# A change to a kernel

A Trainium2 kernel in raw Bass for eight cores. Each change is traced through the code before it is run; then its result is given, and at the end why.

## The inputs

From the reference program:

~~~python
D_MODEL = 1024
BATCH = 1
SEQ = 1024
DEPTH = 1
HEAD_DIM = 64
NSA_HEADS = 8
NSA_KV = 2
SWA_HEADS = 8
SWA_KV = 2
SWA_WINDOW = 128
NSA_CMP_LEN = 32
NSA_CMP_STRIDE = 16
NSA_CMP_HIDDEN = 4 * HEAD_DIM
NSA_SEL_LEN = 64
NSA_TOP_N = 16
NSA_WINDOW = 512
BLOCK_Q = 128
SEL_Q_BLOCK = 64
D_FF = 4 * D_MODEL
LN_EPS = 1e-5
NEG_INF = -1e30
FORCE_SCORE = 1e9
NSA_Q = NSA_HEADS * HEAD_DIM
NSA_KVW = NSA_KV * HEAD_DIM
SWA_Q = SWA_HEADS * HEAD_DIM
SWA_KVW = SWA_KV * HEAD_DIM
IN_SIZES = (NSA_Q, NSA_KVW, NSA_KVW, NSA_KVW, NSA_KVW, NSA_KVW, NSA_KVW, 3 * NSA_HEADS, SWA_Q, SWA_KVW, SWA_KVW, D_MODEL, D_MODEL)
IN_COLS = sum(IN_SIZES)
kernel_name = "nsa_swa_sink_hybrid_deepnorm"
_drawn_inputs = setup_inputs
def setup_inputs(seed: int = 0) -> dict:
    key = jax.random.key(seed)
    ks = jax.random.split(key, 18)
    beta = (8.0 * DEPTH) ** -0.25
    def nrm(k, shape, scale):
        return jax.random.normal(k, shape, jnp.float32) * scale
    return {
        "x": nrm(ks[0], (BATCH, SEQ, D_MODEL), 1.0),
        "w_in": nrm(ks[1], (DEPTH, D_MODEL, IN_COLS), D_MODEL ** -0.5),
        "cmp_pos_k": nrm(ks[2], (DEPTH, NSA_CMP_LEN, HEAD_DIM), 0.02),
        "cmp_w1_k": nrm(ks[3], (DEPTH, NSA_CMP_LEN, HEAD_DIM, NSA_CMP_HIDDEN), (NSA_CMP_LEN * HEAD_DIM) ** -0.5),
        "cmp_w2_k": nrm(ks[4], (DEPTH, NSA_CMP_HIDDEN, HEAD_DIM), NSA_CMP_HIDDEN ** -0.5),
        "cmp_pos_v": nrm(ks[5], (DEPTH, NSA_CMP_LEN, HEAD_DIM), 0.02),
        "cmp_w1_v": nrm(ks[6], (DEPTH, NSA_CMP_LEN, HEAD_DIM, NSA_CMP_HIDDEN), (NSA_CMP_LEN * HEAD_DIM) ** -0.5),
        "cmp_w2_v": nrm(ks[7], (DEPTH, NSA_CMP_HIDDEN, HEAD_DIM), NSA_CMP_HIDDEN ** -0.5),
        "sink_logits": nrm(ks[8], (DEPTH, SWA_HEADS), 0.5),
        "w_branch_a": nrm(ks[9], (DEPTH, NSA_Q, D_MODEL), beta * NSA_Q ** -0.5),
        "w_branch_b": nrm(ks[10], (DEPTH, SWA_Q, D_MODEL), beta * SWA_Q ** -0.5),
        "w_out": nrm(ks[11], (DEPTH, D_MODEL, D_MODEL), beta * D_MODEL ** -0.5),
        "ln1_g": 1.0 + nrm(ks[12], (DEPTH, D_MODEL), 0.02),
        "ln1_b": nrm(ks[13], (DEPTH, D_MODEL), 0.02),
        "w_up": nrm(ks[14], (DEPTH, D_MODEL, D_FF), D_MODEL ** -0.5),
        "w_down": nrm(ks[15], (DEPTH, D_FF, D_MODEL), beta * D_FF ** -0.5),
        "ln2_g": 1.0 + nrm(ks[16], (DEPTH, D_MODEL), 0.02),
        "ln2_b": nrm(ks[17], (DEPTH, D_MODEL), 0.02),
    }
def setup_inputs(seed=0):
    import zlib
    import numpy as np
    out = dict(_drawn_inputs(seed))
    spreads = {}
    factors = {'cmp_pos_k': 8.0,
     'cmp_w1_k': 8.0,
     'cmp_w2_k': 7.933,
     'cmp_pos_v': 8.0,
     'cmp_w1_v': 3.642,
     'sink_logits': 8.0,
     'ln1_g': 2.774,
     'ln2_g': 8.172,
     'ln2_b': 8.219,
     'ln1_b': 6.667}
    for name, (base, spread) in spreads.items():
        noise = np.random.default_rng([zlib.crc32(name.encode()), seed]).standard_normal(out[name].shape)
        drawn = base * np.exp(spread * noise) if base else spread * noise
        out[name] = __import__('jax').numpy.asarray(drawn.astype(out[name].dtype))
    for name, factor in factors.items():
        out[name] = (out[name] * factor).astype(out[name].dtype)
    return out
~~~

## The kernel

This version passes the check below. Parts that the changes do not touch are left out, as marked.

~~~python
from contextlib import ExitStack
import numpy as np
import concourse.bass as bass
from concourse import mybir
F32 = mybir.dt.float32
F32R = mybir.dt.float32r
ALU = mybir.AluOpType
ACT = mybir.ActivationFunctionType
CORES = 8
P = 128
SEQ = 1024
D_MODEL = 1024
HEAD_DIM = 64
HEADS = 8
KV = 2
R = HEADS // KV
CMP_LEN = 32
CMP_STRIDE = 16
CMP_HIDDEN = 4 * HEAD_DIM
# ... lines 20 to 25 left out
BRANCHES = 3
HALF = 512
KT = D_MODEL // P
KB = SEQ // P
OWN = SEQ - P
CB = SEQ // CMP_STRIDE
CT = CMP_LEN * HEAD_DIM // P
# ... lines 33 to 37 left out
HT = HALF // P
QUARTER = HALF // 2
QT = QUARTER // P
SUM_PARTS = [slice(0, HALF), slice(HALF, HALF + QUARTER), slice(HALF + QUARTER, D_MODEL)]
QUARTERS = [slice(q, q + QUARTER) for q in range(0, D_MODEL, QUARTER)]
X_PARTS = [(0, slice(0, HALF)), (0, slice(HALF, SEQ))] + [(k, slice(0, SEQ)) for k in range(1, KT)]
# ... lines 44 to 60 left out
UNITS = ([(f"kv{i}", 2, 2 * P) for i in range(KT // 2)] + [("kb", KT, P)]
# ... lines 62 to 69 left out
U = {name: n for n, (name, _, _) in enumerate(UNITS)}
INPUT_READ = U["ks"]
LATE = U["branch0"]
LAST = len(UNITS) - 1
QUERIES_AT = 194
# ... lines 75 to 82 stand in the diff
    for n in members:
        usable = [s for s, place in enumerate(places) if place[1] <= n <= place[2]]
        slot = min(usable, key=lambda s: (holder.get(s, -1), s))
        slots[n] = slot
        before[n] = holder.get(slot)
        uses[n] = count.get(slot, 0)
# ... lines 89 to 93 left out
RAW_SLOT, RAW_BEFORE, RAW_USE = ring(RAW_RING, range(len(UNITS)))
HI_SLOT, HI_BEFORE, _ = ring(HI_RING, SPLIT)
def attention_units():
    units, seg, block = [], 0, 0
    for kind, g in (("swa", 0), ("swa", 1), ("slc", 0), ("wc", 0), ("slc", 1), ("wc", 1)):
# ... lines 99 to 113 left out
T_BANKS = (4, 5)
OUT_BANK, GATE_BANK = 6, 7
# ... lines 116 to 123 stand in the diff
PARTS = [(u, r) for u in ATT for r in range(R)]
TURNED_BEFORE = [0, 0, 0, ATT[1]["block0"] + len(ATT[1]["blocks"])] + [u["block0"] + len(u["blocks"]) for u in ATT[2:4]]
def attention_order():
    keys = [sum(n for _, _, n, _ in u["row"]) for u, _ in PARTS]
    work = {"project_kw": [6.4], "project_ks": [5.2] * 2,
            "scores": [0.08 * (len(u["row"]) - 1) + 2 * (n + 64 * (len(u["row"]) - 1)) / 2400 for (u, _), n in zip(PARTS, keys)], "maxima": [0.1 * len(u["row"]) + n / 960 for (u, _), n in zip(PARTS, keys)],
            "exp": [0.28 * len(u["row"]) + n / 1200 for (u, _), n in zip(PARTS, keys)], "sums": [0.07] * len(PARTS),
            "scale": [0.18 * len(u["row"]) + n / 1000 for (u, _), n in zip(PARTS, keys)],
            "turn": [0.43] * BLOCKS, "high": [0.48] * BLOCKS, "low": [0.6] * BLOCKS, "weigh": [0.43] * BLOCKS,
            "out_part": [0.48] * len(STEP_END), "out": [0.7] * len(STEP_END),
            "o_high": [0.27] * len(STEP_END), "o_low": [0.34] * len(STEP_END),
# ... lines 135 to 141 stand in the diff
    engines = {"pe": ("project_kw", "project_ks", "gelu_turn", "compress", "turn", "weigh", "scores", "piece", "branch_b", "branch_a"),
# ... lines 143 to 149 stand in the diff
    def handover(producer, engine):
# ... lines 151 to 166 stand in the diff
        if kind in ("scores", "maxima", "exp", "sums", "scale"):
            u, r = PARTS[n]
            first_slc = u["number"] == KV
            return {"scores": {"maxima": n if n == KV * R else n - 1, "piece": HIDDEN_PIECES, "ks_low": 4 * KV if first_slc else 0,
# ... lines 171 to 173 left out
        if kind in ("turn", "high", "low", "weigh"):
# ... lines 175 to 179 left out
        gate = n - HIDDEN_PIECES
        return {"project_kw": lambda: {"piece": HIDDEN_PIECES, **split(U["kw"], 1)},
# ... lines 182 to 184 left out
                "ks_high": lambda: {"project_ks": n // (2 * KV) + 1},
                "ks_low": lambda: {"ks_high": 2 * KV * (n // (2 * KV) + 1)},
                "kw_high": lambda: {"project_kw": 1}, "kw_low": lambda: {"kw_high": 1},
                "hidden_out": lambda: {"piece": HIDDEN_PIECES}, "gelu_cube": lambda: {"hidden_out": 1},
                "gelu_tanh": lambda: {"gelu_cube": 1}, "gelu_end": lambda: {"gelu_tanh": 1},
# ... lines 190 to 201 stand in the diff
                "branch_a": lambda: {"branch_b": HEADS, "o_low": KV + 1, **split(U["branch2"], n)}}[kind]()
    ends = {kind: [] for kind in work}
    free = dict.fromkeys(engines, 0.0)
    order = {engine: [] for engine in engines}
    while any(len(ends[kind]) < len(work[kind]) for kind in work):
# ... lines 207 to 214 left out
        _, _, engine, kind, n, start = min(ready)
# ... lines 216 to 220 left out
def layer(nc, x_t, x_own, key_token, query_token, weights, cmp_w2, cmp_pos, sinks, ln, out):
    ctx = ExitStack()
    base = 16512
    def sb(name, at, shape, dt=F32):
        return nc.alloc_sbuf_tensor_at(name, shape, dt, offset=base + int(at * 1024))
    def sem(name):
        return ctx.enter_context(nc.semaphore(name))
# ... lines 228 to 233 left out
    gate = sb("gate", 0.65625, [P, BRANCHES * HEADS])
# ... lines 235 to 250 left out
    xl = sb("xl", 67, [P, KT, SEQ], F32R)
    xh = sb("xh", 99, [P, KT, SEQ], F32R)
# ... lines 253 to 272 left out
    v_all = sb("v_all", 169, [P, V_SLOT[KB], 2 * HEAD_DIM], F32R)
    k_hi["cmp"] = sb("k_hi_cmp", 184, [P, KV, CB], F32R)
# ... lines 275 to 280 stand in the diff
    g_u = sb("g_u", 161, [P, 2 * CMP_HIDDEN])
# ... lines 282 to 288 stand in the diff
    w2 = sb("w2", 206, [P, 2, 3 * HEAD_DIM])
    ln_rows = sb("ln_rows", 107, [P, 4, D_MODEL])
# ... lines 291 to 296 stand in the diff
    relu = [sb(f"relu{i}", (155, 149)[i], [P, HALF]) for i in range(2)]
    xres = sb("xres", 202, [P, D_MODEL])
    usq = [sb(f"usq{i}", 151 + 2 * i, [P, HALF]) for i in range(2)]
    u_hi = [sb(f"u_hi{i}", 157 + 4 * i, [P, HT, P], F32R) for i in range(2)]
    u_lo = [sb(f"u_lo{i}", 159 + 4 * i, [P, HT, P], F32R) for i in range(2)]
    ps = ctx.enter_context(nc.psum_tensor("ps", [P, 8, HALF], F32))
    def wide(bank):
        return ps[:, bank:bank + 2, :].rearrange("p a b -> p (a b)")
    KC_BANK, VC_BANK, KB_BANK, Q_BANK, HIDDEN_BANK = 0, 2, 4, (5, 6), 7
# ... lines 306 to 311 left out
    Y_BANK, MT_BANK = (0, 2), 4
    HT_BANK, UP_BANK, UT_BANK = (0, 1, 4, 5), (2, 3), (4, 5)
# ... lines 314 to 317 left out
    unit_done = sem("unit_done")
    x_loaded = [sem(f"x_loaded{part}") for part in range(len(X_PARTS))]
# ... lines 320 to 326 stand in the diff
    edge_ready = sem("edge_ready")
    pos_in = sem("pos_in")
# ... lines 329 to 336 left out
    t_swa_ready = sem("t_swa_ready")
    t_win_ready = sem("t_win_ready")
# ... lines 339 to 344 stand in the diff
    q_copied = [sem(f"q_copied_{m}") for m in MIXERS]
    q_turned = sem("q_turned")
# ... lines 347 to 379 left out
    sig_ready = sem("sig_ready")
    y_half_done = sem("y_half_done")
# ... lines 382 to 389 stand in the diff
    z_ready = sem("z_ready")
    stats_ready = sem("stats_ready")
# ... lines 392 to 407 left out
    def sum_part(i):
        return ps[:, SUM_BANK[i], 0:SUM_PARTS[i].stop - SUM_PARTS[i].start]
    def unit(buffers, slots, n):
        _, tiles, cols = UNITS[n]
        return buffers[slots[n]][:, 0:tiles * cols].rearrange("p (t c) -> p t c", t=tiles)
    def raw_of(n):
        return unit(w_raw, RAW_SLOT, n)
# ... lines 415 to 418 left out
    def hi_of(n):
        return unit(w_hi, HI_SLOT, n)
    def lo_of(n):
        return unit(w_lo, RAW_SLOT, n)
# ... lines 423 to 432 left out
    def value_block(u, i):
        what, b, _ = u["blocks"][i]
# ... lines 435 to 457 left out
    def _(sp):
        def load_unit(n):
            if RAW_BEFORE[n] is not None:
                sp.wait_ge(unit_done, RAW_BEFORE[n] + 1)
            elif n >= LATE:
                sp.wait_ge(row_max, SEGS)
                if RAW_RING[RAW_SLOT[n]][0] != QUERIES_AT:
# ... lines 465 to 485 stand in the diff
            sp.dma_start(out[:, cols], final[:, cols]).then_inc(stored, 16)
        sp.wait_ge(stored, 16 * len(SUM_PARTS))
    @block.gpsimd
    def _(pool):
# ... lines 490 to 497 left out
        pool.memset(eps[:, :], LN_EPS).then_inc(eps_ready, 1)
# ... lines 499 to 504 stand in the diff
        pool.wait_ge(key_in, 16)
        pool.tensor_scalar(t_slc[:, :], t_slc[:, :], query[:, :], -1.0, ALU.subtract, ALU.mult).then_inc(distance_step, 1)
        pool.wait_ge(distance_step, 1)
        pool.affine_select(out=t_slc[:, :], in_=t_slc[:, :], pattern=[[-1, SEQ]], compare_op=ALU.is_ge,
                           fill=MASKED, base=OWN, channel_multiplier=1).then_inc(t_slc_ready, 1)
# ... lines 510 to 513 left out
        pool.affine_select(out=t_cmp[:, :], in_=t_cmp[:, :], pattern=[[-CMP_STRIDE, CB]], compare_op=ALU.is_ge,
                           fill=MASKED, base=OWN - (CMP_LEN - 1), channel_multiplier=1).then_inc(t_cmp_ready, 1)
        pool.wait_ge(unit_done, U["cmp_w1_3"] + 1)
# ... lines 517 to 523 left out
        def scale(u, r):
# ... lines 525 to 532 left out
        for _, n in ORDER["pool"]:
            scale(*PARTS[n])
    @block.scalar
    def _(act):
        def split(n):
            for half in range(2):
                split_half(n, half)
        def split_half(n, half):
            act.wait_ge(w_loaded[RAW_SLOT[n]], 16 * (RAW_USE[n] + 1))
            done_before = HI_RING[HI_SLOT[n]][3]
            if HI_BEFORE[n] is not None:
                act.wait_ge(unit_done, HI_BEFORE[n] + 1)
            elif done_before:
                act.wait_ge(unit_done, done_before)
            tiles = halves_of(n)[half]
            act.activation(hi_of(n)[:, tiles], unit(w_raw, RAW_SLOT, n)[:, tiles], ACT.Copy).then_inc(w_hi_ready, 1)
        def keys_high(what, bank, copies=range(2 * KV), half=0):
            for copy in copies:
                g, to = divmod(copy, 2)
                rows = slice(g * HEAD_DIM, (g + 1) * HEAD_DIM)
                act.activation(keys_in(k_hi, what, slice(to * HEAD_DIM, (to + 1) * HEAD_DIM), g, half),
                               keys_out(what, bank, rows), ACT.Copy).then_inc(k_hi_ready[what], 1)
        def queries_high(m):
            act.wait_ge(q_turned, MIXERS.index(m) + 1)
            for head in range(HEADS):
                rows = slice((head % 2) * HEAD_DIM, (head % 2 + 1) * HEAD_DIM)
                act.activation(q_st[m][rows, head, :], ps[rows, QT_BANK[m], (head // 2) * P:(head // 2 + 1) * P],
                               ACT.Copy, scale=query_scale(m, head)).then_inc(q_hi_ready, 1)
        def values_high(group):
            if group < len(VALUES) - 1:
                act.wait_ge(v_done, group + 1)
            else:
# ... lines 565 to 570 stand in the diff
            act.wait_ge(x_loaded[part], 16)
            act.activation(xh[:, k, cols], x_raw[:, k, cols], ACT.Copy).then_inc(xh_ready, 1)
        for name in ("kb", "q0", "q1", "q2", "q3"):
            split(U[name])
# ... lines 575 to 591 stand in the diff
            values_high(group)
        def hidden_out():
            act.wait_ge(unit_done, U["cmp_w1_3"] + 1)
            act.activation(g_in[:, :], ps[:, HIDDEN_BANK, :], ACT.Copy).then_inc(hidden_copied, 1)
        def gelu_tanh():
            act.wait_ge(gelu_step, 3)
            act.activation(g_u[:, :], g_t[:, :], ACT.Tanh, scale=float(GELU_IN)).then_inc(tanh_done, 1)
        def gelu_turned():
            act.wait_ge(g_turn_done, 1)
            act.activation(g_turned[:, :, :, :], ps[:, GT_BANK, :].rearrange("p (a b c) -> p a b c", a=2, b=2),
                           ACT.Copy).then_inc(g_turned_ready, 1)
        def compressed_high():
            act.wait_ge(cmp_done, 1)
            act.activation(k_hi["cmp"][:, :, :], ps[:, CMP_BANK, 0:KV * CB].rearrange("p (g c) -> p g c", g=KV),
                           ACT.Copy).then_inc(cmp_hi_ready, 1)
            act.activation(v_cmp[:, :, 0:HEAD_DIM], cmp_values, ACT.Copy).then_inc(cmp_hi_ready, 1)
# ... lines 608 to 616 left out
        def turned_high(t, u, i):
# ... lines 618 to 621 left out
            act.activation(pt_hi[t % PT_RING][0:rows, :, :],
                           ps[0:rows, T_BANKS[t % 2], :].rearrange("p (r q) -> p r q", r=R),
                           ACT.Copy).then_inc(pt_hi_ready, 1)
        def output_part(step):
# ... lines 626 to 628 left out
            act.activation(o_part[:, :, :], ps[HEAD_DIM:P, OUT_BANK, :].rearrange("p (r q) -> p r q", r=R),
                           ACT.Copy).then_inc(o_part_ready, 1)
# ... lines 631 to 635 left out
        def gate_out(c):
# ... lines 637 to 640 left out
        for kind, n in ORDER["act"]:
# ... lines 642 to 651 left out
            elif kind == "ks_high":
# ... lines 653 to 655 left out
                else:
                    act.wait_ge(unit_done, U["ks"] + 1)
                keys_high("slc", KS_BANK + half, [copy], half)
            elif kind == "kw_high":
                act.wait_ge(unit_done, U["kw"] + 1)
# ... lines 661 to 676 left out
            else:
                split_half(*BESIDE[n])
        act.wait_ge(exp_warm, 1)
# ... lines 680 to 689 stand in the diff
            act.activation(rstd[:, n, 0:1], mean_var[:, n, 1:2], ACT.Sqrt, bias=eps[:, :]).then_inc(std_ready, 1)
        deviation(0)
        for q in range(len(QUARTERS)):
# ... lines 693 to 700 stand in the diff
                act.wait_ge(usq_ready, j - 1)
            act.activation(relu[j % 2][:, :], ps[:, UP_BANK[j % 2], :], ACT.Relu).then_inc(relu_ready, 1)
# ... lines 703 to 707 left out
        def hidden_high(j):
            act.wait_ge(u_turned, j + 1)
            if j >= 2:
                act.wait_ge(unit_done, U[f"down{2 * j - 3}"] + 1)
            act.activation(u_hi[j % 2][:, :, :], ps[:, UT_BANK[j % 2], :].rearrange("p (t q) -> p t q", t=HT),
                           ACT.Copy).then_inc(u_hi_ready, 1)
# ... lines 714 to 729 left out
    def _(dve):
        def split(n):
            for half in range(2):
                split_half(n, half)
        def split_half(n, half):
            dve.wait_ge(w_hi_ready, low_parts(n, half))
            tiles = halves_of(n)[half]
            dve.tensor_tensor(lo_of(n)[:, tiles], unit(w_raw, RAW_SLOT, n)[:, tiles], hi_of(n)[:, tiles],
                              ALU.subtract).then_inc(w_lo_ready, 1)
        def keys_low(what, bank, copies=range(2 * KV), half=0):
            dve.wait_ge(k_hi_ready[what], 2 * KV * (half + 1))
            for copy in copies:
                g, to = divmod(copy, 2)
                rows = slice(g * HEAD_DIM, (g + 1) * HEAD_DIM)
                dve.tensor_tensor(keys_in(k_lo, what, slice(to * HEAD_DIM, (to + 1) * HEAD_DIM), g, half),
                                  keys_out(what, bank, rows), keys_in(k_hi, what, rows, g, half),
                                  ALU.subtract).then_inc(k_lo_ready[what], 1)
        def queries_low(m):
            dve.wait_ge(q_hi_ready, HEADS * (MIXERS.index(m) + 1))
            for head in range(HEADS):
                rows = slice((head % 2) * HEAD_DIM, (head % 2 + 1) * HEAD_DIM)
                other = slice((1 - head % 2) * HEAD_DIM, (2 - head % 2) * HEAD_DIM)
                dve.scalar_tensor_tensor(out=q_st[m][other, head, :],
                                         in0=ps[rows, QT_BANK[m], (head // 2) * P:(head // 2 + 1) * P],
                                         scalar=query_scale(m, head), in1=q_st[m][rows, head, :],
                                         op0=ALU.mult, op1=ALU.subtract).then_inc(q_lo_ready, 1)
        def values_low(group):
            dve.wait_ge(v_hi_ready, group + 1)
            slots, found = value_slots(group)
            dve.tensor_tensor(v_all[:, slots, HEAD_DIM:2 * HEAD_DIM], found, v_all[:, slots, 0:HEAD_DIM],
                              ALU.subtract).then_inc(v_lo_ready, 1)
        def blocks(kind):
            dve.wait_ge(pos_in, 16)
            dve.wait_ge(edge_ready, kind + 1)
            for g in range(KV):
                for parity in range(2):
                    rows = slice(parity * HEAD_DIM, (parity + 1) * HEAD_DIM)
# ... lines 767 to 772 stand in the diff
                split(U["kv0"] + k // 2)
            dve.wait_ge(xh_ready, part + 1)
            dve.tensor_tensor(xl[:, k, cols], x_raw[:, k, cols], xh[:, k, cols], ALU.subtract).then_inc(xl_ready, 1)
        split(U["kb"])
# ... lines 777 to 780 left out
        for name in ("q0", "q1", "q2", "q3"):
            split(U[name])
# ... lines 783 to 795 stand in the diff
                          ALU.is_ge, ALU.mult).then_inc(absent_blocks, 1)
        dve.wait_ge(seen_ready, 1)
        dve.wait_ge(gate_ready, 1)
        cmp_gates = gate[:, :].rearrange("p (h b) -> p h b", b=BRANCHES)[:, :, 0]
# ... lines 800 to 812 left out
        def compressed_low():
            dve.wait_ge(cmp_hi_ready, 2)
            dve.tensor_tensor(k_lo["cmp"][:, :, :], ps[:, CMP_BANK, 0:KV * CB].rearrange("p (g c) -> p g c", g=KV),
                              k_hi["cmp"][:, :, :], ALU.subtract).then_inc(cmp_lo_ready, 1)
            dve.tensor_tensor(v_cmp[:, :, HEAD_DIM:2 * HEAD_DIM], cmp_values, v_cmp[:, :, 0:HEAD_DIM],
                              ALU.subtract).then_inc(cmp_lo_ready, 1)
        TABLE = {"swa": (t_swa, t_swa_ready), "slc": (t_slc, t_slc_ready), "win": (t_win, t_win_ready),
                 "cmp": (t_cmp, t_cmp_ready)}
        def maxima(u, r):
            if TURNED_BEFORE[u["number"]]:
                dve.wait_ge(probs_turned, TURNED_BEFORE[u["number"]])
            elif u["kind"] == "swa":
                dve.wait_ge(unit_done, U["cmp_w1_3"] + 1)
            else:
                dve.wait_ge(unit_done, INPUT_READ + 1)
            dve.wait_ge(scores_done, u["part0"] + r + 1)
            head = R * u["g"] + r
            for s, (what, _, keys, at) in enumerate(u["row"]):
# ... lines 831 to 835 left out
                dve.tensor_tensor_reduce(out=probs(u)[:, r, at:at + keys],
                                         in0=score_row(u["part0"] + r)[:, at + score_skip(u, what):at + score_skip(u, what) + keys],
                                         in1=table[:, :],
                                         scale=slope(u["mixer"], head),
# ... lines 840 to 866 left out
        for kind, n in ORDER["dve"]:
# ... lines 868 to 890 left out
        def branch_done(side, half):
            if half == 0:
                dve.wait_ge(y_half_done, side + 1)
            else:
                dve.wait_ge(unit_done, U["branch0"] + 2 * side + 2)
        dve.wait_ge(sig_ready, 1)
        for half, cols in enumerate(halves):
            branch_done(0, half)
            dve.tensor_tensor(side_b[:, cols], sig[:, cols], ps[:, Y_BANK[0] + half, :], ALU.mult).then_inc(gated, 1)
        def merge(half):
            dve.wait_ge(sig_ready, 2)
            branch_done(1, half)
            cols = halves[half]
            dve.tensor_tensor(merged[:, cols], sig[:, D_MODEL + half * HALF:D_MODEL + (half + 1) * HALF],
# ... lines 905 to 922 stand in the diff
                if i < len(SUM_PARTS) - 1:
                    dve.wait_ge(sum_part_done, (len(SUM_PARTS) - 1) * n + i + 1)
                else:
                    dve.wait_ge(unit_done, done_units)
                dve.scalar_tensor_tensor(out=dst[:, cols], in0=rest[:, cols], scalar=ALPHA, in1=sum_part(i),
                                         op0=ALU.mult, op1=ALU.add).then_inc(z_ready, 1)
                dve.wait_ge(z_ready, len(SUM_PARTS) * n + i + 1)
# ... lines 930 to 936 left out
        def centre(n, dst, cols):
            dve.scalar_tensor_tensor(out=dst[:, cols], in0=dst[:, cols], scalar=mean_var[:, n, 0:1],
                                     in1=ln_rows[:, 2 * n, cols], op0=ALU.subtract, op1=ALU.mult).then_inc(centred, 1)
# ... lines 940 to 947 left out
        def normed_low(q):
            dve.wait_ge(ht_hi_ready, q + 1)
            dve.tensor_tensor(turned_lo[:, q * QT:(q + 1) * QT, :],
                              ps[:, HT_BANK[q], 0:QUARTER].rearrange("p (t q) -> p t q", t=QT),
                              turned_hi[:, q * QT:(q + 1) * QT, :], ALU.subtract).then_inc(ht_lo_ready, 1)
# ... lines 953 to 962 left out
        def hidden_low(j):
# ... lines 964 to 970 stand in the diff
            split(U[f"down{2 * j}"])
            if j + 1 < FC:
                split(U[f"down{2 * j + 1}"])
            hidden_low(j)
            if j + 2 < FC:
                split(U[f"up{2 * j + 4}"])
# ... lines 977 to 986 left out
    def _(pe):
        def product(outs, stat_hi, stat_lo, moving_hi, moving_lo, first, last):
            for n, (stat, moving) in enumerate(((stat_hi, moving_hi), (stat_hi, moving_lo), (stat_lo, moving_hi))):
                for to, columns in zip(outs, range(len(outs))):
                    done = pe.matmul(to, stat, moving[columns], start=first and n == 0, stop=last and n == 2)
            return done
        def weights_ready(n, t):
            half, rest = divmod(t, UNITS[n][1] // 2)
            if rest == 0:
                pe.wait_ge(w_lo_ready, low_parts(n, half))
        def whole_ready(n):
            pe.wait_ge(w_loaded[RAW_SLOT[n]], 16 * (RAW_USE[n] + 1))
# ... lines 999 to 1006 left out
        for _ in range(8):
# ... lines 1008 to 1051 left out
        for group, (blocks, bank) in enumerate(VALUES):
# ... lines 1053 to 1086 left out
        def turn_gelu():
            pe.wait_ge(gelu_ready, 1)
            for kind in range(2):
                for f in range(2):
                    at = (2 * kind + f) * P
# ... lines 1092 to 1132 left out
        def turn_probs(t, u, i):
            what, _, at = u["blocks"][i]
# ... lines 1135 to 1159 left out
        def piece_of_unit(piece):
            n, quarter = PIECE_UNITS[piece // 4], piece % 4
            tiles = UNITS[n][1] // 4
            return n, range(quarter * tiles, (quarter + 1) * tiles)
        def hidden_piece(piece):
            n, tiles = piece_of_unit(piece)
            i = n - U["cmp_w1_0"]
# ... lines 1167 to 1178 stand in the diff
            c, k = divmod(piece - HIDDEN_PIECES, KT)
# ... lines 1180 to 1190 stand in the diff
            side = MIXERS.index(m)
            n, t = U["branch0"] + 2 * side + k // 2, k % 2
            if half == 0:
                if k % 2 == 0:
                    pe.wait_ge(o_lo_ready, KV * side + k // 2 + 1)
                weights_ready(n, t)
# ... lines 1197 to 1199 left out
            if half == 1 and t == 1:
                done.then_inc(unit_done, 1)
            elif half == 0 and k == HEADS // 2 - 1:
                done.then_inc(y_half_done, 1)
        for kind, n in ORDER["pe"]:
# ... lines 1205 to 1229 left out
        def turn_merged(half):
# ... lines 1231 to 1233 left out
            for j in range(HT):
                at = half * HALF + j * P
# ... lines 1236 to 1238 left out
        for half in range(2):
# ... lines 1240 to 1246 left out
        def wide_product(k, parts, stat_hi, stat_lo, n, t, first, last):
            weights_ready(n, t)
            return product([sum_part(i) for i in parts], stat_hi[:, k, :], stat_lo[:, k, :],
                           [hi_of(n)[:, t, SUM_PARTS[i]] for i in parts], [lo_of(n)[:, t, SUM_PARTS[i]] for i in parts],
                           first, last)
        def parts_apart(stat_hi, stat_lo, n0, first_k, last_k):
            for i in range(len(SUM_PARTS)):
                for k in range(first_k, last_k):
                    n, t = n0 + (k - first_k) // 2, (k - first_k) % 2
                    done = wide_product(k, (i,), stat_hi, stat_lo, n, t, False, k == last_k - 1)
                    if i == len(SUM_PARTS) - 1 and t == 1:
# ... lines 1258 to 1274 stand in the diff
                at = QUARTERS[q].start + j * P
                done = pe.transpose(ps[:, HT_BANK[q], j * P:(j + 1) * P], h[:, at:at + P], ident[:, :])
            done.then_inc(h_turned, 1)
        pe.wait_ge(gated, 4)
        for _ in range(10):
            pe.matmul(ps[:, UP_BANK[1], :], turned_hi[:, 0, :], turned_hi[:, 0:HT, :].rearrange("p t q -> p (t q)"),
                      start=True, stop=True)
        turn_normed(0)
        def up(j):
            if j < 2:
                pe.wait_ge(gated, 4)
            else:
                pe.wait_ge(relu_ready, j - 1)
            for k in range(KT):
# ... lines 1289 to 1296 left out
                if t == KT // 2 - 1:
                    done.then_inc(unit_done, 1)
# ... lines 1299 to 1309 left out
        def down(j):
            pe.wait_ge(u_lo_ready, j + 1)
            if j == 0:
                pe.wait_ge(z_ready, len(SUM_PARTS))
# ... lines 1314 to 1316 left out
            for f in range(HT):
                n, t = U[f"down{2 * j + f // 2}"], f % 2
                done = wide_product(f, range(len(SUM_PARTS)), u_hi[j % 2], u_lo[j % 2], n, t, j == 0 and f == 0, False)
                if t == 1:
                    done.then_inc(unit_done, 1)
# ... lines 1322 to 1329 left out
def weight_units(w_in, cmp_w1_k, cmp_w1_v, w_branch_a, w_branch_b, w_out, w_up, w_down):
# ... lines 1331 to 1341 left out
    for name, count, cols in UNITS:
# ... lines 1343 to 1345 left out
        kind = name.rstrip("0123456789")
# ... lines 1347 to 1353 left out
        elif kind in ("out", "down"):
            found.append(tiles(w_out if kind == "out" else w_down, i * count * P, count, 0, cols))
        else:
            w, parts = sources[kind]
# ... lines 1358 to 1390 left out
~~~

## The check

Each version is built for the chip and then run in the instruction-level simulator with its race detector on. The run must end, and the outputs must be finite and agree with the reference within bounds. A version can fail by a data race, a semaphore race, a deadlock, NaN or inf, wrong values, a read of memory that it has not written, or a refusal by the build. The simulator fills memory that was never written with NaN and refuses most reads of bytes that still belong to an earlier tile.

## Change 1, to the kernel above

~~~diff
--- before.py
+++ after.py
@@ -75,8 +75,8 @@
 RAW_RING = ([(3 + 8 * i, 0, LAST) for i in range(5)] + [(67, INPUT_READ + 6, LAST), (QUERIES_AT, LATE + 3, LAST)]
             + [(at, LATE + 7, LAST) for at in (75, 83, 91, 99, 131, 177)])
 HI_RING = ([(43 + 8 * i, 0, LAST, 0) for i in range(3)] + [(169 + 8 * i, 0, U["q3"], 0) for i in range(2)]
-           + [(186, LATE + 2, LAST, LATE)] + [(at, U["out2"], LAST, U["out0"]) for at in (123, 139)])
-WHOLE = [n for n, (name, _, _) in enumerate(UNITS) if name.startswith(("cmp_w1", "gate"))]
+           + [(186, LATE + 2, LAST, LATE)] + [(at, U["up0"], LAST, U["out0"]) for at in (123, 139)])
+WHOLE = [n for n, (name, _, _) in enumerate(UNITS) if name.startswith("out")]
 SPLIT = [n for n in range(len(UNITS)) if n not in WHOLE]
 def ring(places, members):
     slots, before, uses, holder, count = {}, {}, {}, {}, {}
@@ -116,8 +116,8 @@
 PIECE_UNITS = [n for n, (name, _, _) in enumerate(UNITS) if name.startswith(("cmp_w1", "gate"))]
 PIECES = 4 * len(PIECE_UNITS)
 HIDDEN_PIECES = 4 * 4
-BESIDE = [(n, half) for n in SPLIT if U["kw"] <= n < U["out2"] for half in range(2)]
-LOADS = list(range(U["gate0"], U["out2"]))
+SPLIT0 = U["cmp_w1_1"]
+BESIDE = [(n, half) for n in SPLIT if SPLIT0 <= n < U["out0"] for half in range(2)]
 CLOSING = {u["block0"] + len(u["blocks"]) - 1: u for u in ATT if u["closes"]}
 FIRST_A = 2
 STEP_END = sorted(CLOSING)
@@ -135,7 +135,7 @@
             "ks_high": [0.48] * 4 * KV, "ks_low": [0.6] * 4 * KV, "kw_high": [1.3], "kw_low": [1.6],
             "hidden_out": [0.48], "gelu_cube": [1.7], "gelu_tanh": [0.5], "gelu_end": [1.1], "gelu_turn": [0.43], "exp_table": [1.4], "sigmoid": [2.3, 0.95],
             "gelu_turned": [0.48], "compress": [0.9], "cmp_high": [0.32], "cmp_low": [0.4],
-            "piece": [0.87] * PIECES, "load": [3.0] * len(LOADS), "gate_out": [0.48] * 4,
+            "piece": [0.64] * PIECES, "gate_out": [0.48] * 4,
             "split_high": [UNITS[n][1] * UNITS[n][2] / 2150 for n, _ in BESIDE],
             "split_low": [UNITS[n][1] * UNITS[n][2] / 1800 for n, _ in BESIDE],
             "branch_b": [0.64] * HEADS, "branch_a": [0.64] * FIRST_A}
@@ -143,7 +143,7 @@
                "act": ("out_part", "o_high", "hidden_out", "gelu_tanh", "gelu_turned", "cmp_high", "ks_high", "kw_high",
                        "high", "exp", "gate_out", "exp_table", "sigmoid", "split_high"),
                "dve": ("out", "o_low", "gelu_cube", "gelu_end", "cmp_low", "kw_low", "low", "sums", "maxima", "ks_low",
-                       "split_low"), "pool": ("scale",), "dma": ("load",)}
+                       "split_low"), "pool": ("scale",)}
     eager = {"split_high": -0.3, "split_low": -0.3, "piece": -0.1, "branch_b": -0.1, "branch_a": -0.1,
              "project_kw": -0.2, "project_ks": -0.2}
     engine_of = {kind: engine for engine, kinds in engines.items() for kind in kinds}
@@ -151,16 +151,12 @@
         return 0.2 if "pe" in (engine_of[producer], engine) else 0.14
     def unit_end(n, slot):
         if n is None:
-            return {"piece": PIECES} if slot is not None and HI_RING[slot][3] else {}
+            return {"piece": PIECES} if HI_RING[slot][3] else {}
         if n < U["cmp_w1_0"]:
             return {}
         if n in (U["kw"], U["ks"]):
             return {"project_kw": 1} if n == U["kw"] else {"project_ks": 2}
-        if n >= U["branch2"]:
-            return {"branch_a": FIRST_A}
         return {"piece": 4 * (PIECE_UNITS.index(n) + 1)} if n in PIECE_UNITS else {"branch_b": HEADS}
-    def loaded(n):
-        return {"load": LOADS.index(n) + 1} if n in LOADS else {}
     def split(n, half):
         return {"split_low": sum(part <= (n, half) for part in BESIDE)}
     def needs(kind, n):
@@ -190,12 +186,11 @@
                 "gelu_turn": lambda: {"gelu_end": 1}, "gelu_turned": lambda: {"gelu_turn": 1},
                 "compress": lambda: {"gelu_turned": 1}, "cmp_high": lambda: {"compress": 1},
                 "cmp_low": lambda: {"cmp_high": 1},
-                "piece": lambda: {"project_ks": 2 * (gate >= 0), **loaded(PIECE_UNITS[n // 4]),
+                "piece": lambda: {"project_ks": 2 * (gate >= 0), **split(PIECE_UNITS[n // 4], n % 4 // 2),
                                   "hidden_out": gate >= 0, "gate_out": max(0, gate) // KT},
                 "exp_table": lambda: {"gelu_tanh": 1}, "sigmoid": lambda: {"exp": len(PARTS), "gate_out": 2 * (n + 1)},
                 "gate_out": lambda: {"piece": HIDDEN_PIECES + KT * (n + 1), "compress": 1},
-                "load": lambda: {**unit_end(RAW_BEFORE[LOADS[n]], None), **({"project_ks": 2} if RAW_BEFORE[LOADS[n]] is None else {})},
-                "split_high": lambda: {**unit_end(HI_BEFORE[BESIDE[n][0]], HI_SLOT[BESIDE[n][0]]), **loaded(BESIDE[n][0])},
+                "split_high": lambda: unit_end(HI_BEFORE[BESIDE[n][0]], HI_SLOT[BESIDE[n][0]]),
                 "split_low": lambda: {"split_high": n + 1},
                 "branch_b": lambda: {"piece": PIECES, "maxima": len(PARTS), "o_low": n % (HEADS // 2) // 2 + 1,
                                      **split(U["branch0"] + n % (HEADS // 2) // 2, n % 2)},
@@ -275,6 +270,8 @@
     k_lo["cmp"] = sb("k_lo_cmp", 184.5, [P, KV, CB], F32R)
     v_cmp = sb("v_cmp", 185, [CB, KV, 2 * HEAD_DIM], F32R)
     cx_raw = [sb(f"cx_raw{i}", 131 + 8 * i, [P, CT, KV * CB]) for i in range(2)]
+    cx_lo = [sb(f"cx_lo{i}", 131 + 8 * i, [P, CT, KV * CB], F32R) for i in range(2)]
+    cx_hi = [sb(f"cx_hi{i}", 147 + 8 * i, [P, CT, KV * CB], F32R) for i in range(2)]
     vt_rows = sb("vt_rows", 163, [P, TURNED_TOKENS])
     g_in = sb("g_in", 157, [P, 2 * CMP_HIDDEN])
     g_t = sb("g_t", 159, [P, 2 * CMP_HIDDEN])
@@ -282,7 +279,8 @@
     g_out = sb("g_out", 163, [P, 2 * CMP_HIDDEN])
     g_turned = sb("g_turned", 157, [P, 2, 2, P])
     sig = sb("sig", 157, [P, 2 * D_MODEL])
-    xo = sb("xo", 186, [P, KT, P])
+    xoh = sb("xoh", 186, [P, KT, P], F32R)
+    xol = sb("xol", 190, [P, KT, P], F32R)
     q_st = {m: sb(f"q_st_{m}", QUERIES_AT + 4 * i, [P, HEADS, P], F32R) for i, m in enumerate(MIXERS)}
     q_rows = sb("q_rows", 202, [P, 2, HALF])
     t_slc = sb("t_slc", 202, [P, SEQ])
@@ -291,6 +289,7 @@
     merged = sb("merged", 147, [P, D_MODEL])
     final = sb("final", 147, [P, D_MODEL])
     side_b = sb("side_b", 151, [P, D_MODEL])
+    turned = sb("turned", 165, [P, KT, P])
     turned_hi = sb("turned_hi", 165, [P, KT, P], F32R)
     turned_lo = sb("turned_lo", 169, [P, KT, P], F32R)
     h = sb("h", 173, [P, D_MODEL])
@@ -320,7 +319,7 @@
     idle_ready = sem("idle_ready")
     xh_ready = sem("xh_ready")
     xl_ready = sem("xl_ready")
-    xo_in = sem("xo_in")
+    own_copied = sem("own_copied")
     ident_step = sem("ident_step")
     ident_ready = sem("ident_ready")
     eps_ready = sem("eps_ready")
@@ -339,6 +338,8 @@
     absent_blocks = sem("absent_blocks")
     t_cmp_ready = sem("t_cmp_ready")
     cx_ready = sem("cx_ready")
+    cx_hi_ready = sem("cx_hi_ready")
+    cx_lo_ready = sem("cx_lo_ready")
     selected_half_done = sem("selected_half_done")
     k_hi_ready = {what: sem(f"k_hi_ready_{what}") for what in KEYS}
     k_lo_ready = {what: sem(f"k_lo_ready_{what}") for what in KEYS}
@@ -382,8 +383,7 @@
     gated = sem("gated")
     merged_ready = sem("merged_ready")
     merged_turned = sem("merged_turned")
-    mt_hi_ready = sem("mt_hi_ready")
-    mt_lo_ready = sem("mt_lo_ready")
+    mt_ready = sem("mt_ready")
     sum_part_done = sem("sum_part_done")
     xres_in = sem("xres_in")
     ln_in = [sem(f"ln_in{i}") for i in range(2)]
@@ -465,21 +465,20 @@
                     sp.wait_ge(values_done, BLOCKS)
             elif n > INPUT_READ:
                 sp.wait_ge(unit_done, INPUT_READ + 1)
+                sp.wait_ge(own_copied, 2)
             sp.dma_start(unit(w_raw, RAW_SLOT, n), weights[n]).then_inc(w_loaded[RAW_SLOT[n]], 16)
         for part, (k, cols) in enumerate(X_PARTS):
             if part == 0 or (k % 2 == 0 and k > 0):
                 load_unit(U["kv0"] + k // 2)
             sp.dma_start(x_raw[:, k, cols], x_t[k][:, cols]).then_inc(x_loaded[part], 16)
-        load_unit(U["kb"])
-        sp.dma_start(xo[:, :, :], x_t[:, :, OWN:SEQ].rearrange("k p s -> p k s")).then_inc(xo_in, 16)
-        for n in range(U["q0"], U["out2"]):
+        for n in range(U["kb"], U["up0"]):
             load_unit(n)
         sp.wait_ge(row_max, SEGS)
         sp.dma_start(xres[:, :], x_own).then_inc(xres_in, 16)
         sp.wait_ge(probs_turned, ATT[5]["block0"])
         for i in range(4):
             sp.dma_start(ln_rows[:, i, :], ln[i].partition_broadcast(P)).then_inc(ln_in[i // 2], 16)
-        for n in range(U["out2"], len(UNITS)):
+        for n in range(U["up0"], len(UNITS)):
             load_unit(n)
         for part, cols in enumerate(SUM_PARTS):
             sp.wait_ge(shifted, len(QUARTERS) + part + 1)
@@ -499,6 +498,9 @@
         for kind in range(2):
             blocks = cx_raw[kind][:, :, :].rearrange("p t (g c) -> p t g c", g=KV)
             pool.memset(blocks[:, :, :, CB - 1:CB], 0.0).then_inc(edge_ready, 1)
+        pool.wait_ge(xl_ready, len(X_PARTS))
+        pool.tensor_copy(xoh[:, :, :], xh[:, :, OWN:SEQ]).then_inc(own_copied, 1)
+        pool.tensor_copy(xol[:, :, :], xl[:, :, OWN:SEQ]).then_inc(own_copied, 1)
         pool.wait_ge(q_turned, 2)
         pool.dma_start(t_slc[:, :], key_token.partition_broadcast(P)).then_inc(key_in, 16)
         pool.wait_ge(query_in, 16)
@@ -565,6 +567,9 @@
                 act.wait_ge(unit_done, U["v1"] + 1)
             slots, found = value_slots(group)
             act.activation(v_all[:, slots, 0:HEAD_DIM], found, ACT.Copy).then_inc(v_hi_ready, 1)
+        def blocks_high(kind):
+            act.wait_ge(cx_ready, 2 * KV * (kind + 1))
+            act.activation(cx_hi[kind][:, :, :], cx_raw[kind][:, :, :], ACT.Copy).then_inc(cx_hi_ready, 1)
         for part, (k, cols) in enumerate(X_PARTS):
             if part == 0 or (k % 2 == 0 and k > 0):
                 split(U["kv0"] + k // 2)
@@ -575,17 +580,21 @@
         act.wait_ge(unit_done, U["kb"] + 1)
         keys_high("swa", KB_BANK)
         split(U["v0"])
-        split(U["v1"])
         act.wait_ge(unit_done, U["q1"] + 1)
         act.activation(q_rows[:, 0, :], ps[:, Q_BANK[0], :], ACT.Copy).then_inc(q_copied[0], 1)
+        split(U["v1"])
         act.wait_ge(unit_done, U["q3"] + 1)
         act.activation(q_rows[:, 1, :], ps[:, Q_BANK[1], :], ACT.Copy).then_inc(q_copied[1], 1)
+        blocks_high(0)
+        split(U["cmp_w1_0"])
         act.wait_ge(vt_done, 1)
         act.activation(vt_rows[:, :], ps[:, VT_BANK, 0:TURNED_TOKENS], ACT.Copy).then_inc(vt_copied, 1)
         queries_high("swa")
         for group in range(len(VALUES)):
             if group == 3:
                 queries_high("nsa")
+            if group == 1:
+                blocks_high(1)
             if group == len(VALUES) - 1:
                 act.wait_ge(unit_done, U["v1"] + 1)
                 act.activation(gate[:, :], ps[:, VALUES[group][1], 3 * KVW:VALUE_COLS], ACT.Sigmoid).then_inc(gate_ready, 1)
@@ -680,10 +689,9 @@
         act.activation(warm[:, :], eps[:, :], ACT.Sqrt).then_inc(sqrt_warm, 1)
         for half in range(2):
             act.wait_ge(merged_turned, half + 1)
-            act.activation(turned_hi[:, half * HT:(half + 1) * HT, :],
-                           ps[:, MT_BANK + half, :].rearrange("p (t q) -> p t q", t=HT), ACT.Copy).then_inc(mt_hi_ready, 1)
-            split(U[f"out{half + 2}"])
-        for name in ("up0", "up1", "up2"):
+            act.activation(turned[:, half * HT:(half + 1) * HT, :],
+                           ps[:, MT_BANK + half, :].rearrange("p (t q) -> p t q", t=HT), ACT.Copy).then_inc(mt_ready, 1)
+        for name in ("up0", "up1", "up2", "up3"):
             split(U[name])
         def deviation(n):
             act.wait_ge(var_ready, n + 1)
@@ -693,8 +701,6 @@
             act.wait_ge(h_turned, q + 1)
             act.activation(turned_hi[:, q * QT:(q + 1) * QT, :],
                            ps[:, HT_BANK[q], 0:QUARTER].rearrange("p (t q) -> p t q", t=QT), ACT.Copy).then_inc(ht_hi_ready, 1)
-            if q >= 2:
-                split_half(U["up3"], q - 2)
         def relu_out(j):
             act.wait_ge(unit_done, U[f"up{2 * j + 1}"] + 1)
             if j >= 2:
@@ -767,6 +773,10 @@
                     dve.tensor_tensor(cx_raw[kind][rows, :, g * CB:(g + 1) * CB - 1], block_tokens(kind, g, parity),
                                       pos_t[rows, kind, :].unsqueeze(2).to_broadcast([HEAD_DIM, CT, CB - 1]),
                                       ALU.add).then_inc(cx_ready, 1)
+        def blocks_low(kind):
+            dve.wait_ge(cx_hi_ready, kind + 1)
+            dve.tensor_tensor(cx_lo[kind][:, :, :], cx_raw[kind][:, :, :], cx_hi[kind][:, :, :],
+                              ALU.subtract).then_inc(cx_lo_ready, 1)
         dve.memset(idle[:, :], 0.0).then_inc(idle_ready, 1)
         for part, (k, cols) in enumerate(X_PARTS):
             if part == 0 or (k % 2 == 0 and k > 0):
@@ -783,13 +793,17 @@
         dve.wait_ge(unit_done, U["kb"])
         blocks(0)
         split(U["v0"])
+        keys_low("swa", KB_BANK)
         split(U["v1"])
-        keys_low("swa", KB_BANK)
         blocks(1)
+        blocks_low(0)
+        split(U["cmp_w1_0"])
         queries_low("swa")
         for group in range(len(VALUES)):
             if group == 3:
                 queries_low("nsa")
+            if group == 1:
+                blocks_low(1)
             values_low(group)
         dve.wait_ge(t_slc_ready, 1)
         dve.tensor_scalar(t_cmp[:, :], t_slc[:, :].rearrange("p (c t) -> p c t", t=CMP_STRIDE)[:, :, 0], MASKED / 2, MASKED,
@@ -905,18 +919,9 @@
                               ps[:, Y_BANK[1] + half, :], ALU.mult).then_inc(gated, 1)
             dve.wait_ge(gated, 2 + half + 1)
             dve.tensor_tensor(merged[:, cols], merged[:, cols], side_b[:, cols], ALU.add).then_inc(merged_ready, 1)
-        def merged_low(half):
-            dve.wait_ge(mt_hi_ready, half + 1)
-            dve.tensor_tensor(turned_lo[:, half * HT:(half + 1) * HT, :],
-                              ps[:, MT_BANK + half, :].rearrange("p (t q) -> p t q", t=HT),
-                              turned_hi[:, half * HT:(half + 1) * HT, :], ALU.subtract).then_inc(mt_lo_ready, 1)
-        merge(0)
-        merged_low(0)
-        split_half(U["out2"], 0)
-        merge(1)
-        split_half(U["out2"], 1)
-        merged_low(1)
-        for name in ("out3", "up0", "up1"):
+        for half in range(2):
+            merge(half)
+        for name in ("up0", "up1", "up2"):
             split(U[name])
         def moments(n, rest, done_units, dst):
             for i, cols in enumerate(SUM_PARTS):
@@ -964,7 +969,6 @@
             dve.wait_ge(u_hi_ready, j + 1)
             dve.tensor_tensor(u_lo[j % 2][:, :, :], ps[:, UT_BANK[j % 2], :].rearrange("p (t q) -> p t q", t=HT),
                               u_hi[j % 2][:, :, :], ALU.subtract).then_inc(u_lo_ready, 1)
-        split(U["up2"])
         for j in range(FC):
             if j + 1 < FC:
                 split(U[f"up{2 * j + 3}"])
@@ -1167,12 +1171,12 @@
             kind = i // 2
             if piece == 0:
                 pe.wait_ge(q_lo_ready, 2 * HEADS)
-            pe.wait_ge(cx_ready, 2 * KV * (kind + 1))
-            whole_ready(n)
+            pe.wait_ge(cx_lo_ready, kind + 1)
             for tt in tiles:
+                weights_ready(n, tt)
                 t = (i % 2) * CT // 2 + tt
-                done = pe.matmul(ps[:, HIDDEN_BANK, kind * CMP_HIDDEN:(kind + 1) * CMP_HIDDEN], cx_raw[kind][:, t, :],
-                                 raw_of(n)[:, tt, :], start=t == 0, stop=t == CT - 1)
+                done = product([ps[:, HIDDEN_BANK, kind * CMP_HIDDEN:(kind + 1) * CMP_HIDDEN]], cx_hi[kind][:, t, :],
+                               cx_lo[kind][:, t, :], [hi_of(n)[:, tt, :]], [lo_of(n)[:, tt, :]], t == 0, t == CT - 1)
                 if tt == UNITS[n][1] - 1:
                     done.then_inc(unit_done, 1)
         def gate_piece(piece):
@@ -1180,11 +1184,12 @@
             n, (t,) = piece_of_unit(piece)
             if c == 0 and k == 0:
                 pe.wait_ge(hidden_copied, 1)
-                pe.wait_ge(xo_in, 16)
-            whole_ready(n)
+                pe.wait_ge(own_copied, 2)
+            weights_ready(n, t)
             if k == 0 and c:
                 pe.wait_ge(gate_copied, c)
-            done = pe.matmul(ps[:, GATE_BANK, :], xo[:, k, :], raw_of(n)[:, t, :], start=k == 0, stop=k == KT - 1)
+            done = product([ps[:, GATE_BANK, :]], xoh[:, k, :], xol[:, k, :], [hi_of(n)[:, t, :]], [lo_of(n)[:, t, :]],
+                           k == 0, k == KT - 1)
             if t == KT // 2 - 1:
                 done.then_inc(unit_done, 1)
         def branch_product(m, half, k):
@@ -1258,17 +1263,28 @@
                         done.then_inc(unit_done, 1)
                 if i < len(SUM_PARTS) - 1:
                     done.then_inc(sum_part_done, 1)
+        def out_product(k, parts):
+            n, t = U["out0"] + k // 2, k % 2
+            whole_ready(n)
+            for i in parts:
+                done = pe.matmul(sum_part(i), turned[:, k, :], raw_of(n)[:, t, SUM_PARTS[i]], start=k == 0, stop=k == KT - 1)
+            return done
         for k in range(HT):
-            n, t = U["out0"] + k // 2, k % 2
             if k == 0:
-                pe.wait_ge(mt_lo_ready, 1)
-            done = wide_product(k, range(len(SUM_PARTS)), turned_hi, turned_lo, n, t, k == 0, False)
-            if t == 1:
+                pe.wait_ge(mt_ready, 1)
+            done = out_product(k, range(len(SUM_PARTS)))
+            if k % 2 == 1:
                 done.then_inc(unit_done, 1)
             if k == 1:
                 turn_merged(1)
-        pe.wait_ge(mt_lo_ready, 2)
-        parts_apart(turned_hi, turned_lo, U["out2"], HT, KT)
+        pe.wait_ge(mt_ready, 2)
+        for i in range(len(SUM_PARTS)):
+            for k in range(HT, KT):
+                done = out_product(k, (i,))
+                if i == len(SUM_PARTS) - 1 and k % 2 == 1:
+                    done.then_inc(unit_done, 1)
+            if i < len(SUM_PARTS) - 1:
+                done.then_inc(sum_part_done, 1)
         def turn_normed(q):
             pe.wait_ge(shifted, q + 1)
             for j in range(QT):
~~~

### Trace

1. The hunks, in diff order.
 - Rings: high slots 123 and 139 open at `up0`; `WHOLE` becomes the out units, so `cmp_w1` and gate units are split.
 - Scheduler: `BESIDE` starts at `cmp_w1_1`; the "load" kind and "dma" engine go; piece cost and needs change.
 - Buffers: `cx_lo` over `cx_raw`; `cx_hi` at 147 and 155; `xoh` 186 and `xol` 190 for `xo`; `turned` at 165.
 - Semaphores: `own_copied`, `cx_hi_ready`, `cx_lo_ready`, `mt_ready` are new; `xo_in`, `mt_hi_ready`, `mt_lo_ready` go.
 - SP: the `xo` load goes, `own_copied` guards early reuse, all out units load in the first loop.
 - Pool copies the own columns. ACT and DVE add `blocks_high`/`blocks_low` and the `cmp_w1_0` split, and move the `v1` and `up` splits.
 - PE: hidden and gate pieces take three products; the out projection takes one fp32 product.

2. Unit numbers. The printed order constraints suggest kv 0-3, kb 4, q 5-8, v 9-10, cmp_w1 11-14, kw 15, ks 16, gates 17-24, branches 25-28, out 29-32, up0 33. Part of `UNITS` is left out, so this is a consistent reading only. High ring by hand: 0 to 4 take slots 0 to 4; 5, 6, 7, 8 take 0, 1, 2, 3; v0 takes 0 behind q0; v1 takes 1 behind q1; cmp_w1_0 takes 2 behind q2; cmp_w1_1 takes 0 behind v0. ACT splits v0, waits for q1, splits v1, waits for q3, then splits cmp_w1_0. Each predecessor is finished or depends only on earlier splits, so no circle appears here.

3. Do the DVE and ACT orders pair up? `low_parts(n, half)` is left out; both engines split in ascending unit order: v0, v1, cmp_w1_0, then `BESIDE` from cmp_w1_1. DVE runs `blocks(0)`, v0, `keys_low`, v1, `blocks(1)`, `blocks_low(0)`. ACT `keys_high("swa")` precedes its v0 split, so `keys_low` is fed. ACT `blocks_high(0)` needs `cx_ready` 4, raised by `blocks(0)` (two heads times two parities). `blocks_low(0)` needs `cx_hi_ready` 1, which needs q3, whose low parts DVE already made. `blocks_high(1)` needs 8, before DVE's group 1. PE values of group 0 need v0 and v1, both split by then. The waits make progress.

4. Bytes of `cx_hi`. Each is 16 * 128 * 4 = 8 KiB, so 147-155 and 155-163. `x_raw`'s place is left out; ACT writes after `cx_ready` 4, which follows all DVE `xl` subtractions in DVE order, so a lower half there would have been read. `g_in` at 157 is written after `unit_done` reaches cmp_w1_3 + 1; by then every PE read of `cx_hi[1]` is complete. `vt_rows` begins at 163, outside. The edge column is zeroed by Pool, and `blocks` waits on `edge_ready`, so `blocks_high` reads full tiles. `cx_lo` overwrites `cx_raw` elementwise under the same address and no later reader of `cx_raw` is printed.

5. Hidden product. PE waits `cx_lo_ready` kind + 1, then `weights_ready`. `product` starts at t == 0, n == 0 and stops at t == 15, n == 2. kind 1 issues another start in `HIDDEN_BANK`, after kind 0 has finished accumulating in disjoint columns. The Trainium skill's PSUM page says a start clears only the bits and not the data, so kind 0's sums stay.

6. `xoh` and `xol`: 8 * 128 * 4 = 4 KiB each, 186-190 and 190-194, up to `QUERIES_AT` 194 exactly. `v_cmp` takes 185-186. The copies read `xh` and `xl` after `xl_ready` 9, and each `xl` follows its `xh`. Gate pieces wait `own_copied` 2. The high slot at 186 opens at branch2 with a wait for `unit_done` 25, when all gates are read. Slot 67 covers part of `xl`; its first loader, n > `INPUT_READ`, waits `own_copied` 2. Could another writer reach `xh` without that wait? DVE waits `t_slc_ready`, which Pool raises after the copies; some other residents of 67-131 are left out, and nothing printed shows a collision. Pool touches SBUF only, which it may.

7. High ring at the end: gates rotate over slots 0 to 2; b0 slot 1, b1 slot 2, b2 slot 5, b3 slot 0. up0 takes 6, up1 takes 7, up2 takes 1 behind b0, up3 takes 2 behind b1. All are free once the branches finish, so ACT's split of up0 to up3 before `deviation(0)` does not wait for out units. DVE splits up0 to up2, then up3 in trip j = 0, keeping order. Slot 139 lies over `cx_lo[1]`, long read.

8. SP. out3 is unit 32 = `LATE + 7`, so it takes a new slot at 75 and waits `row_max` and, off `QUERIES_AT`, the printed `values_done` `BLOCKS`. Loading it before `xres` and the layer-norm rows delays them only; attention reads neither.

9. Out projection. `turned` and the raw weights are both F32. k = 0..3 go to all parts with start at k == 0; k = 4..7 part by part, stop at 7. `unit_done` rises at k = 1, 3, 5, 7, four times; `sum_part_done` twice. Both match what `moments` waits for. `mt_ready` 1 gates k = 0, and 2 gates k = 4; `turn_merged(1)` sits after k = 1, so ACT's second copy is fed. DVE no longer waits between `merge(0)` and `merge(1)`.

10. New alias. The ten warming matmuls read `turned_hi[:, 0:HT, :]`, whose first write under that name now comes later, at `h_turned` 1. Their bytes 165-167 were written through `turned`, and PE waited `mt_ready` for that. Is this an unwritten or refused read? The bytes are written and finite, the tensors are placed by fixed address with no release between them, and the product goes to `UP_BANK[1]`, restarted by `up`. A check by name would object; none is shown for fixed-address tensors. ACT's later `turned_hi` write follows h, which follows all out products, so no overwrite race.

11. Precision. Each new split product drops only low times low; the same scheme serves keys and queries. The dropped term is tiny. The out product gets finer.

12. Weighing. No certain fault appears. The riskiest new access is the warming read of `turned_hi` over bytes written as `turned`, ordered by `pe.wait_ge(mt_ready, 2)`; next is reuse of the `xl` area, closed by `sp.wait_ge(own_copied, 2)`. The forecast is a pass, with doubt left by the alias and by hidden address lines.

Verdict before the run: it passes the check (chance of passing: 66 in 100).

### Result

The version read memory that it had not written, or went out of bounds.

~~~text
RuntimeError: Attempt to read data for sbuf tensor turned_hi_158 (id: 115) accessed memory that's potentially conflicting with
  - turned_157 (line 220, 
~~~

## Trying a fix

Step 10 names this read. `turned_hi_158` is read by the ten warming matmuls over bytes last written as `turned_157`; line 220 is the allocation in `sb`, and the message is cut there. The warming operands must name `turned`, which holds those bytes then.

~~~diff
--- before.py
+++ after.py
@@ -1294,5 +1294,5 @@
         pe.wait_ge(gated, 4)
         for _ in range(10):
-            pe.matmul(ps[:, UP_BANK[1], :], turned_hi[:, 0, :], turned_hi[:, 0:HT, :].rearrange("p t q -> p (t q)"),
+            pe.matmul(ps[:, UP_BANK[1], :], turned[:, 0, :], turned[:, 0:HT, :].rearrange("p t q -> p (t q)"),
                       start=True, stop=True)
         turn_normed(0)
~~~

PE passed `mt_ready` 2 before the warming matmuls, so `turned` is whole, and both operands are F32. ACT writes `turned_hi` only after `h_turned`, raised by transposes that PE issues behind these reads, so no race opens. The output shape and bank stay the same. The doubt left is a second fault later in the feed-forward part or a value beyond its bound, which the early stop could have hidden. Chance of passing: 86 in 100.

The patched version passed the check.

The run confirms that the warming read was the refused one and that nothing else fails the check; the patched version was not run on a chip. The patch only quiets the check: the loop reads the same bytes, now as F32, for a product that no printed line reads. It gives up the F32R operands there. "must name `turned`" is too strong: leaving out the warming loop would also remove the read.

## Why change 1 failed

The rule comes from the stated check: most reads of bytes that still belong to an earlier tile are refused. It goes by the tensor that last took the bytes, so a semaphore that orders the write before the read does not satisfy it.

The passing kernel filled `turned_hi` itself in the merged copy, and PE waited for `mt_lo_ready`, which follows that copy.

On a chip the bytes would have been written before `mt_ready` reached 2, and the warming product serves no printed reader, so this looks like a checker-only objection (not run).

The trace in hindsight. Step 10 reached the exact place and then closed it wrongly. It noted that the first write of `turned_hi` "now comes later", but relied on the bytes being "written and finite" and on fixed addresses with "no release between them". It added: "A check by name would object; none is shown for fixed-address tensors." The stated check does say that the simulator refuses most reads of bytes that still belong to an earlier tile, and nothing in it exempts tensors placed at a fixed offset.

Two printed facts sufficed: `turned` and `turned_hi` share offset 165, and the only printed write of `turned_hi` waits for `h_turned`, which comes after the warming loop in PE's order.

Step 12 ranked this read as the riskiest but called it ordered by `pe.wait_ge(mt_ready, 2)`. That wait orders the bytes in time; it does not make them belong to `turned_hi`. The patched version keeps that wait as it was and changes only the name that the loop reads.

To carry over. When a change moves a producer's writes to a second tensor name at the same address, list every remaining read of the old name, warming matmuls with unused results included, and check that the latest write of those bytes before each read is under that name; a semaphore that orders the bytes does not satisfy this check.
